# A change to a kernel

A Trainium2 kernel in Tile. Each change is traced through the code before it is run; then its result is given, and at the end why.

## The inputs

From the reference program:

~~~python
D_MODEL = 1024
BATCH = 1
SEQ = 256
DEPTH = 2
DN_ALPHA = (2.0 * DEPTH) ** 0.25
DN_BETA = (8.0 * DEPTH) ** -0.25
LN_EPS = 1e-5
NEG_INF = -1e30
D_FF = 256 * ((8 * D_MODEL // 3 + 255) // 256)
MACARON_WEIGHT = 0.5
CONV_CH = D_MODEL
CONV_WIDTH = 31
SSM_D_INNER = D_MODEL
SSM_HEAD_DIM = 64
SSM_HEADS = SSM_D_INNER // SSM_HEAD_DIM
SSM_GROUPS = 4
SSM_HEADS_PER_GROUP = SSM_HEADS // SSM_GROUPS
SSM_STATE = 128
SSM_CONV_WIDTH = 4
SSM_CHUNK = 256
SSM_CONV_DIM = SSM_D_INNER + 2 * SSM_GROUPS * SSM_STATE
NSA_HEAD_DIM = 64
NSA_HEADS = D_MODEL // NSA_HEAD_DIM
NSA_KV_HEADS = 4
NSA_GQA = NSA_HEADS // NSA_KV_HEADS
CMP_LEN = 32
CMP_STRIDE = 16
CMP_HIDDEN = 2 * NSA_HEAD_DIM
SEL_BLOCK = 64
N_SELECT = 16
WINDOW = 512
Q_BLOCK = 64
FORCED_SCORE = 1e4
ROPE_THETA = 10000.0
N_BRANCH = 3
A_IN = 2 * CONV_CH
B_IN = 2 * SSM_D_INNER + 2 * SSM_GROUPS * SSM_STATE + SSM_HEADS
C_IN = NSA_HEADS * NSA_HEAD_DIM + 6 * NSA_KV_HEADS * NSA_HEAD_DIM + 3 * NSA_HEADS
def setup_inputs(seed=0):
    out = dict(first_inputs(seed))
    for name, value in second_inputs(seed + 1).items():
        if name != "x":
            out[name + "_2"] = value
    return out
def setup_inputs(seed=0):
    import zlib
    import numpy as np
    out = dict(_drawn_inputs(seed))
    spreads = {}
    factors = {'ada_b': 8.0,
     'conv_a_b': 8.0,
     'norm_a_g': 8.0,
     'norm_a_b': 8.0,
     'ssm_conv_b': 8.0,
     'ssm_a_log': 2.668,
     'ssm_d': 6.433,
     'ssm_norm_w': 8.0,
     'cmp_pe_k': 8.0,
     'cmp_pe_v': 8.0,
     'cmp_k_w1': 8.0,
     'cmp_k_w2': 8.0,
     'cmp_v_w1': 4.925,
     'cmp_v_w2': 4.173,
     'norm_mix_2': 3.054,
     'att_q_norm_2': 8.0,
     'att_k_norm_2': 8.0,
     'att_sinks_2': 61.792,
     'm_head_norm_2': 7.019}
    for name, (base, spread) in spreads.items():
        noise = np.random.default_rng([zlib.crc32(name.encode()), seed]).standard_normal(out[name].shape)
        drawn = base * np.exp(spread * noise) if base else spread * noise
        out[name] = __import__('jax').numpy.asarray(drawn.astype(out[name].dtype))
    for name, factor in factors.items():
        out[name] = (out[name] * factor).astype(out[name].dtype)
    return out
~~~

## The kernel

This version passes the check below. Parts that the changes do not touch are left out, as marked.

~~~python
import itertools
import math
from contextlib import ExitStack
import numpy as np
import concourse.bass as bass
import concourse.tile as tile
from concourse import mybir
from concourse._compat import with_exitstack
F32 = mybir.dt.float32
F32R = mybir.dt.float32r
BF16 = mybir.dt.bfloat16
AF = mybir.ActivationFunctionType
# ... lines 13 to 15 left out
P = 128
T = 256
D = 1024
KT = 8
DEPTH = 2
ALPHA = (2.0 * DEPTH) ** 0.25
# ... lines 22 to 26 left out
C_ID = 0
C_CAUS = 128
C_STRICT = 256
C_TCAUS = 384
# ... lines 31 to 48 left out
PC_PEK = PC_SNW + 8
PC_PEV = PC_PEK + 16
# ... lines 51 to 60 left out
DW = D + 32
# ... lines 62 to 75 left out
@with_exitstack
def net_kernel(ctx, tc, a, out, dbg=None):
    nc = tc.nc
    V, S, G, E = nc.vector, nc.scalar, nc.gpsimd, nc.tensor
    const = ctx.enter_context(tc.tile_pool(name="const", bufs=1))
    wraw = ctx.enter_context(tc.tile_pool(name="wraw", bufs=4))
    wsp = ctx.enter_context(tc.tile_pool(name="wsp", bufs=4))
    big = ctx.enter_context(tc.tile_pool(name="big", bufs=1))
    ring = ctx.enter_context(tc.tile_pool(name="ring", bufs=2))
    small = ctx.enter_context(tc.tile_pool(name="small", bufs=2))
    dram = ctx.enter_context(tc.tile_pool(name="dram", bufs=1, space=bass.MemoryType.DRAM))
    p_y = ctx.enter_context(tc.tile_pool(name="p_y", bufs=1, space=PSUM))
    p_mm = ctx.enter_context(tc.tile_pool(name="p_mm", bufs=2, space=PSUM))
    p_tp = ctx.enter_context(tc.tile_pool(name="p_tp", bufs=2, space=PSUM))
    LIVE = 4
    def y_tile(i):
        return p_y.tile([P, 2, 512], F32, tag="y%d" % i, name="y%d" % i)
    def mm_tile():
        return p_mm.tile([P, 512], F32, tag="mm", name="mm")
    def tp_tile():
        return p_tp.tile([P, 512], F32, tag="tp", name="tp")
    def rt(tag, n, bufs, dt=F32):
        return ring.tile([P, n], dt, tag=tag, name=tag, bufs=bufs)
    def bt(tag, n, dt=F32):
        return big.tile([P, n], dt, tag=tag, name=tag)
    def f(ap):
        return ap.bitcast(F32)
    def bc(ap, n):
        return ap.unsqueeze(2).to_broadcast([ap.shape[0], ap.shape[1], n])
    def bm(ap, n):
        return ap.unsqueeze(1).to_broadcast([ap.shape[0], n, ap.shape[1]])
    def tsl(tt):
        return slice(tt * P, (tt + 1) * P)
    cst = const.tile([P, NCONST], F32, name="cst")
    S.dma_start(cst[:, :P], a["consts"][:, :P])
# ... lines 111 to 128 stand in the diff
    def sin_t(tt, n):
        return cst[:, C_SIN + tt * 64:C_SIN + tt * 64 + n]
    def load_half(src, half, raw=None):
        n = max(D, src.shape[-1] // 2)
        if raw is None:
            raw = wraw.tile([P, DW], F32, tag="raw", name="raw")[:, :n]
        state["load"] = nc.sync.dma_start(raw, src[:, half * n:(half + 1) * n])
        return raw
    def split_half(src, half, c, room=None, eng=V):
        raw = load_half(src, half)
        hi, lo = room() if room else (wsp.tile([P, DW], F32R, tag=t, name=t)[:, :raw.shape[-1]] for t in ("hi", "lo"))
        S.activation(hi, raw, AF.Copy)
        eng.tensor_tensor(lo, raw, f(hi), op=ALU.subtract)
        return tuple(x.rearrange("p (k c) -> p k c", c=c) for x in (hi, lo))
    def split(u):
        u.w = split_half(u.ch.src, u.half, u.c, u.early or u.room)
    def spare(i):
        t = bt(("xyh", "xyl", "e8b", "ca")[i], 2 * D, F32R)
        return t[:, :D], t[:, D:]
    def set_early(items):
        units = [it for it in items if isinstance(it, Unit)][:4]
        for i, u in enumerate(units):
            u.early = lambda i=i: spare(i)
        return units
    def split_early(units):
        for u in units:
            split(u)
            yield
    sides = []
    uid = itertools.count()
    def add_side(gen, rate, front=True):
        sides.insert(0 if front else len(sides), [gen, rate, 0.0])
        return gen
    def drain(gen):
        for _ in gen:
# ... lines 164 to 228 left out
    def tt_split(group, body, between, halves=1):
# ... lines 230 to 232 left out
        for j, (ch, half, c) in enumerate(group):
# ... lines 234 to 242 left out
        def second():
            for h in range(halves):
                for j, u in enumerate(held):
# ... lines 246 to 250 left out
        ch, st = Chunk(src), {}
# ... lines 252 to 258 left out
    def proj_rows(srcs, xT, evac, c=512, between=None, psf=None):
        st = {}
# ... lines 261 to 265 left out
        nh = len(group)
        def body(j, tt, _, w):
# ... lines 268 to 272 left out
            if j == nh - 1:
# ... lines 274 to 276 left out
        if between is not None:
            n0 = nh
            items += tt_split(group[:n0], body, between)
        for j in range(n0, nh):
# ... lines 281 to 303 left out
    def new_xT(tag="xT"):
        return tuple(bt(tag + s, KT * T, F32R).rearrange("p (k t) -> p k t", t=T) for s in "hl")
    def rows_to_T(row, tt, xT, k0=0, nk=KT, gcol=None, bcol=None):
        hi, lo = xT
        ts = tsl(tt)
        for q in range(0, nk, 4):
            n = min(4, nk - q)
            ps = tp_tile()
            for j in range(n):
                E.transpose(ps[:, j * P:(j + 1) * P], row[:, (q + j) * P:(q + j + 1) * P], ident)
            pv = ps[:, :n * P].rearrange("p (k t) -> p k t", t=P)
            ks = slice(k0 + q, k0 + q + n)
            if gcol is not None:
                u = rt("t2", 512, 3).rearrange("p (k t) -> p k t", t=P)
                for j in range(n):
                    gc = gcol[:, q + j:q + j + 1]
                    if bcol is None:
                        S.activation(u[:, j], pv[:, j], AF.Copy, scale=gc)
                    else:
                        S.activation(u[:, j], pv[:, j], AF.Identity, scale=gc, bias=bcol[:, q + j:q + j + 1])
                pv = u[:, :n]
            ia = S.activation(hi[:, ks, ts], pv, AF.Copy)
            iv = V.tensor_sub(lo[:, ks, ts], pv, f(hi[:, ks, ts]))
        return iv, ia
    def norm_T(norm, row, tt, xT, gcol, bcol=None):
        hi, lo = xT
# ... lines 330 to 335 left out
        def turn(p):
            tps[p] = tp_tile()[:, :w * P]
            for j in range(w):
                E.transpose(tps[p][:, tsl(j)], row[:, tsl(p * w + j)], ident)
        fill(0)
        turn(0)
        for p in range(n):
# ... lines 343 to 347 left out
            for j in range(w):
# ... lines 349 to 355 left out
                elif bcl is None:
                    S.activation(u[:, j], pv[:, j], AF.Copy, scale=gc)
                else:
                    S.activation(u[:, j], pv[:, j], AF.Identity, scale=gc, bias=bcl)
            ks = slice(p * w, (p + 1) * w)
            ia = S.activation(hi[:, ks, ts], u, AF.Copy)
            iv = V.tensor_sub(lo[:, ks, ts], u, f(hi[:, ks, ts]))
        return iv, ia
    def rsqrt_col(dst, src, scale, eps):
        V.tensor_scalar(dst, src, scale, eps, op0=ALU.mult, op1=ALU.add)
        G.tensor_tensor(dst, dst, mhalf[:, :dst.shape[1]], op=ALU.pow)
    def ln_stats(st, eps=1e-5):
# ... lines 368 to 373 left out
    crow = const.tile([P, D], F32, name="crow")
    growd = dram.tile([DEPTH * 3, D], F32, name="growd")
# ... lines 376 to 379 left out
    def silu_c():
        nc.sync.dma_start(crow[0:1], a["c"])
        for half in range(2):
            tp = tp_tile()
            hs = slice(half * 512, half * 512 + 512)
            E.matmul(tp, ones[0:1, :P], crow[0:1, hs], start=True, stop=True)
# ... lines 386 to 389 left out
        V.scalar_tensor_tensor(raw, raw, 1.0, crow, op0=ALU.mult, op1=ALU.mult, accum_out=col[:, k:k + 1])
    pace = {"after": ()}
    def ada_stream():
        for l, j in [(l, j) for l in range(DEPTH) for j in range(9)][2:]:
            col = const.tile([P, KT], F32, name="mod%d_%d" % (l, j))
# ... lines 395 to 401 left out
            if j % 3 == 2:
                yield
                tp = tp_tile()
                E.transpose(tp[0:KT, :P], col, ident)
                gr = rt("t1", T, 4)[0:KT, :P]
                S.activation(gr, tp[0:KT, :P], AF.Copy, scale=(1.0 if j == 5 else 0.5))
                nc.sync.dma_start(growd[l * 3 + j // 3].rearrange("(k p) -> k p", p=P), gr)
                mods[(l, j, "row")] = True
    def set_pace(r, after=None):
# ... lines 411 to 426 left out
        V.scalar_tensor_tensor(g, sc, 1.0, lg, op0=ALU.add, op1=ALU.mult)
        V.scalar_tensor_tensor(b, sc, 1.0, lb, op0=ALU.add, op1=ALU.mult)
        V.tensor_add(b, b, sh)
        return g, b
    hd = [dram.tile([P, D], F32, name="hd%d" % tt) for tt in range(2)]
    def row_pair():
        return [bt("row%d" % tt, D) for tt in range(2)]
# ... lines 434 to 445 left out
    class Ln:
        def __init__(self, l, i, y, src):
            self.l, self.i, self.y, self.src = l, i, y, src
            self.last = l == DEPTH - 1 and i == 2
# ... lines 450 to 460 left out
        def fetch(self):
            l, i = self.l, self.i
            need((l, 3 * i + 2, "row"))
# ... lines 464 to 467 left out
            late_load(self.grow, growd[l * 3 + i:l * 3 + i + 1].to_broadcast([P, D]))
            self.gr = []
            for q in range(2):
                yield
                self.gr.append(rt("t4", D, 2))
                late_load(self.gr[q], a["lnrow"][l, i, q:q + 1].to_broadcast([P, D]))
        def stats(self, tt):
            r, y = self.rows[tt], self.y[tt]
            st = small.tile([P, 2, 6], F32, tag="bnst", name="bnst")
            with behind(self.ins):
# ... lines 478 to 491 left out
                else:
                    self.norm[tt] = lambda cs: S.activation(r[:, cs], r[:, cs], AF.Identity, scale=rs, bias=nb)
# ... lines 494 to 497 left out
        def residual(self, tts=(0, 1)):
            with behind(self.ins):
                for tt in tts:
# ... lines 501 to 503 left out
                    S.activation(r, r, AF.Copy, scale=ALPHA)
# ... lines 505 to 534 left out
    def rms_norm(row, pre, eps, out, sq, prepare=None):
        ss = small.tile([P, 2], F32, tag="ss", name="ss")
        for half in range(2):
# ... lines 538 to 540 left out
            S.activation(sq[:, hs], row[:, hs], AF.Square, scale=pre / math.sqrt(D), accum_out=ss[:, half:half + 1])
# ... lines 542 to 544 left out
        return lambda cs: V.tensor_scalar(out[:, cs], row[:, cs], rs, pre, op0=ALU.mult, op1=ALU.mult)
# ... lines 546 to 553 left out
    def split_hidden(sg):
        hh, hl = new_hidden()
        sv = sg.rearrange("p (m t) -> p m t", t=T)
        S.activation(hh, sv, AF.Copy)
        V.tensor_sub(hl, sv, f(hh))
        return hh, hl
# ... lines 560 to 576 left out
    def first_hidden(srcs, xT, rows, between, hids):
# ... lines 578 to 581 left out
        def body(j, tt, _, w):
# ... lines 583 to 592 left out
            n = r.shape[1] // T
# ... lines 594 to 598 left out
    def hidden_T(r, tt, hids):
        tp = tp_tile()
        for m in range(2 * len(hids)):
            E.transpose(tp[:, tsl(m)], r[:, tsl(m)], ident)
        for i, hid in enumerate(hids):
            hh, hl = (x[:, :, tsl(tt)] for x in hid)
            tv = tp[:, i * T:(i + 1) * T].rearrange("p (m t) -> p m t", t=P)
            S.activation(hh, tv, AF.Copy)
            V.tensor_sub(hl, tv, f(hh))
# ... lines 608 to 644 left out
    def swiglu(st, ps):
        if not st:
            sg = rt("t2d", 512, 2)
            S.activation(sg, ps, AF.Silu)
            st.append(sg)
# ... lines 650 to 657 left out
    def relu2(st, ps):
        sg = rt("t2d", 512, 2)
        S.activation(sg, ps, AF.Relu)
        S.activation(sg, sg, AF.Square)
        return sg
    def rope_rows(dst, ps, cos, sin, n):
        pp = ps.shape[0]
        t1 = rt("rp", 512, 1).rearrange("p (n d) -> p n d", d=HD)[:pp, :n]
# ... lines 666 to 669 left out
    def stage():
        return rt("stk", 8 * P, 1, F32R).rearrange("p (n c) -> p n c", c=P)
    def stack_q(qrow, g):
        st = stage()
        for tt in range(2):
            row, sv = qrow[:, tt, 4 * g:4 * g + 4], st[:, 4 * tt:4 * tt + 4]
            S.activation(sv[:, :, 0:HD], row, AF.Copy)
            V.tensor_sub(sv[:, :, HD:P], row, f(sv[:, :, 0:HD]))
        yield
        qT = rt("q4", 4 * T, 2, F32R).rearrange("p (h t) -> p h t", t=T)
        for tt in range(2):
            ps = tp_tile()
            for j in range(4):
                E.transpose(ps[:, j * P:(j + 1) * P], f(st[:, 4 * tt + j]), ident)
            S.activation(qT[:, :, tsl(tt)], ps.rearrange("p (h t) -> p h t", t=P), AF.Copy)
        yield qT
    def stack_k(krow, g, nbr):
        st = stage()
        for tt in range(2):
            row, sv = krow[:, tt, :, g], st[:, 4 * tt:4 * tt + 2 * nbr]
            hi, lo = sv[:, 0:nbr], sv[:, nbr:2 * nbr]
            S.activation(hi[:, :, 0:HD], row, AF.Copy)
            S.activation(hi[:, :, HD:P], row, AF.Copy)
            V.tensor_sub(lo[:, :, 0:HD], row, f(hi[:, :, 0:HD]))
            G.tensor_copy(lo[:, :, HD:P], f(lo[:, :, 0:HD]))
        yield
        kT = rt("k4", 4 * T, 2, F32R)[:, :2 * nbr * T].rearrange("p (s b t) -> p s b t", s=2, t=T)
        for tt in range(2):
            ps = tp_tile()
            for j in range(2 * nbr):
                E.transpose(ps[:, j * P:(j + 1) * P], f(st[:, 4 * tt + j]), ident)
            S.activation(kT[:, :, :, tsl(tt)], ps[:, :2 * nbr * P].rearrange("p (s b t) -> p s b t", s=2, t=P), AF.Copy)
        yield kT
    def softplus_log(x, pp, al):
        e, u = al()[:pp], al()[:pp]
        S.activation(e, x, AF.Abs)
        S.activation(e, e, AF.Exp, scale=-1.0)
        yield
        V.tensor_scalar(u, e, LOG1P[-1], None, op0=ALU.mult)
        for n, c in enumerate(reversed(LOG1P[:-1])):
            V.scalar_tensor_tensor(u, u, c, e, op0=ALU.add, op1=ALU.mult)
# ... lines 711 to 723 stand in the diff
        for tt in range(2):
            E.transpose(tp[:, tsl(tt)], stk[:, tsl(tt)], ident)
        S.activation(rows, tp[:, :T].rearrange("p (a b) -> p a b", a=2), AF.Copy)
        return rows
    def quarters():
# ... lines 729 to 745 stand in the diff
        E.matmul(cp[:, 0:T], kk[:, 0:P], qq, start=True, stop=True)
        E.matmul(cp[:, T:T + P], kk[:, P:T], qq[:, P:T], start=True, stop=True)
        cbm = rt("cbm", T + P, 1)
        mk = cst[:, C_CB01:C_CB01 + T]
        V.tensor_mul(cbm[:, 0:T], cp[:, 0:T], mk)
        V.tensor_mul(cbm[:, T:], cp[:, T:T + P], mk[:, 0:P])
        return cbm
    def decayed_sum(yv, sg, xv):
        E.matmul(yv[:, 0], sg[:, 0:P], xv(0), start=True, stop=True)
        E.matmul(yv[:, 1], sg[:, P:T], xv(0), start=True, stop=False)
        E.matmul(yv[:, 1], sg[:, T:], xv(1), start=False, stop=True)
    def att_scores(qT, kT, r0, tt, nbr, sink=None, prev_mask=None):
        nk = (tt + 1) * P
        ps = y_tile(1)
        pv = ps.rearrange("p r (b t) -> p r b t", t=T)[:, :, 0:nbr, 0:nk]
        for r in range(2):
            sv, qv = pv[:, r], qT[:, r0 + r, tsl(tt)]
            E.matmul(sv, qv, kT[:, 0, 0:nbr, 0:nk], start=True, stop=False)
            E.matmul(sv, qv, kT[:, 1, 0:nbr, 0:nk], start=False, stop=False)
            if prev_mask is not None and tt == 1:
                E.matmul(sv[:, :, 0:P], identb, bm(prev_mask, nbr), start=False, stop=False)
            E.matmul(sv[:, :, tsl(tt)], identb, bm(caus_b, nbr), start=False, stop=True)
        mx = small.tile([P, 2, 2], F32, tag="amx", name="amx")[:, :, 0:nbr]
        V.tensor_reduce(mx, pv, axis=AX.X, op=ALU.max)
        neg = small.tile([P, 2, 2], F32, tag="aneg", name="aneg")[:, :, 0:nbr]
        if sink is None:
            V.tensor_scalar(neg, mx, -0.125, None, op0=ALU.mult)
        else:
            sk = sink.unsqueeze(2)
            V.scalar_tensor_tensor(neg, mx, 0.125, sk, op0=ALU.mult, op1=ALU.max)
            V.tensor_scalar(neg, neg, -1.0, None, op0=ALU.mult)
        sums = small.tile([P, 2, 2], F32, tag="asum", name="asum", bufs=3)[:, :, 0:nbr]
        pr = rt("t4", D, 2).rearrange("p (r b t) -> p r b t", r=2, t=T)[:, :, 0:nbr, 0:nk]
        for r in range(2):
            for b in range(nbr):
                S.activation(pr[:, r, b], pv[:, r, b], AF.Exp, scale=0.125, bias=neg[:, r, b:b + 1],
                             accum_out=sums[:, r, b:b + 1])
        if sink is not None:
            es = small.tile([P, 2, 1], F32, tag="aes", name="aes")
            V.tensor_add(es, neg, sk)
            S.activation(es, es, AF.Exp)
            V.tensor_add(sums, sums, es)
        return pr, sums
    def att_transpose(pr, tt, nbr):
        pTs = []
        n = 2 * nbr
        for kt in range(tt + 1):
            tp = tp_tile()
            for r in range(2):
                for b in range(nbr):
                    E.transpose(tp[:, tsl(r * nbr + b)], pr[:, r, b, tsl(kt)], ident)
            pT = rt("t2", 512, 3)[:, :n * P]
            S.activation(pT, tp[:, :n * P], AF.Copy)
# ... lines 799 to 804 left out
    def compress(l, st, i):
        pc = pcols[l]
        z = st["z"]
        c0 = (PC_PEK, PC_PEV)[i]
        blk = rt("t4", D, 2)[:, :960].rearrange("p (j h n) -> p j h n", h=4, n=NCMP)
        for j in range(16):
            S.activation(blk[:, j], z[:, :, bass.ds(2 * j, NCMP, step=16)], AF.Identity, bias=pc[:, c0 + j:c0 + j + 1])
# ... lines 812 to 814 left out
        ps = tp_tile()[:, :60]
# ... lines 816 to 818 left out
        S.activation(x, ps, AF.Copy)
        S.activation(u, ps, AF.Square)
        yield
        V.tensor_scalar(u, u, 0.044715, 1.0, op0=ALU.mult, op1=ALU.add)
        V.tensor_mul(u, u, x)
        S.activation(u, u, AF.Tanh, scale=math.sqrt(2.0 / math.pi))
        yield
        V.scalar_tensor_tensor(u, u, 1.0, x, op0=ALU.add, op1=ALU.mult)
        if i == 0:
            V.tensor_scalar(u, u, 0.5, None, op0=ALU.mult)
            yield
            tp = tp_tile()
# ... lines 831 to 835 left out
            yield
            tp2 = tp_tile()
            E.transpose(tp2[:, 0:60], kst[0:60].rearrange("p a b -> p (a b)"), ident[0:60, 0:60])
            kc = bt("kc", T)[:, 0:60]
            S.activation(kc, tp2[:, 0:60], AF.Copy)
            st["kc"] = kc
        else:
            rep = rt("t2", 512, 3).rearrange("p (g r n) -> p g r n", g=4, r=4)
            G.memset(rep, 0.0)
            V.tensor_scalar(rep[:, :, :, 0:NCMP],
                            u.rearrange("p (h n) -> p h n", n=NCMP).unsqueeze(2).to_broadcast([P, 4, 4, NCMP]),
                            0.5, None, op0=ALU.mult)
            yield
            tp = tp_tile()
            for g in range(4):
                E.matmul(tp[:, g * HD:(g + 1) * HD], rep[:, g].rearrange("p r n -> p (r n)"),
                         pc[:, PC_W2V:PC_W2V + HD], start=True, stop=True)
            vc = bt("vc", T)
            S.activation(vc, tp[:, :T], AF.Copy)
            st["vc"] = vc
        yield
    def small_project(l, st, ps):
        pc = pcols[l]
        al = quarters()
        stk, gt = al(), al()
        G.memset(stk, 0.0)
        it = S.activation(gt[64:112], ps[64:112, :T], AF.Tanh, scale=0.5)
        V.tensor_scalar(stk[64:112], gt[64:112], 0.5, 0.5, op0=ALU.mult, op1=ALU.add)
        x = gt[0:16]
        S.activation(x, ps[0:16, :T], AF.Identity, bias=pc[0:16, PC_DTB:PC_DTB + 1])
        for lp in softplus_log(x, 16, al):
            yield
        V.scalar_tensor_tensor(stk[0:16], x, 0.0, lp, op0=ALU.max, op1=ALU.add)
        an = small.tile([P, 1], F32, tag="an", name="an")
        with behind([it]):
            S.activation(an[0:16], pc[0:16, PC_ALG:PC_ALG + 1], AF.Exp)
        da, acs = al()[0:16], al()[0:16]
# ... lines 873 to 879 stand in the diff
    def cmp_scores(st, qT, g, tt):
        gate = st["rows"][:, tt, 64:112].rearrange("p (h b) -> p h b", b=3)[:, 4 * g:4 * g + 4, 0]
        sp = tp_tile()[:, :60]
        for r in range(4):
            E.matmul(sp[:, r * NCMP:(r + 1) * NCMP], f(qT[:, r, tsl(tt)]), st["kc"][:, g * NCMP:(g + 1) * NCMP],
                     start=True, stop=True)
        sc = rt("t1", T, 4)[:, :60].rearrange("p (h n) -> p h n", n=NCMP)
        madd = cst[:, C_CMPADD + tt * NCMP:C_CMPADD + (tt + 1) * NCMP]
        m01 = cst[:, C_CMP01 + tt * NCMP:C_CMP01 + (tt + 1) * NCMP]
        V.scalar_tensor_tensor(sc, sp.rearrange("p (h n) -> p h n", n=NCMP), 0.125, bm(madd, 4), op0=ALU.mult, op1=ALU.add)
        mx = small.tile([P, 4], F32, tag="cmx", name="cmx")
        V.tensor_reduce(mx, sc, axis=AX.X, op=ALU.max)
        V.tensor_sub(sc, sc, bc(mx, NCMP))
        S.activation(sc, sc, AF.Exp)
        pcp = rt("t1", T, 4)[:, :P].rearrange("p (r n) -> p r n", n=32)
        G.memset(pcp, 0.0)
        V.tensor_reduce(mx, sc, axis=AX.X, op=ALU.add)
        V.reciprocal(mx, mx)
        V.tensor_mul(mx, mx, gate)
        V.tensor_mul(sc, sc, bc(mx, NCMP))
        V.tensor_mul(pcp[:, :, 0:NCMP], sc, bm(m01, 4))
        return pcp
    def cmp_transpose(pcp):
        tp = tp_tile()[:, :P]
        E.transpose(tp, pcp.rearrange("p r n -> p (r n)"), ident)
        pcT = rt("pct", P, 2)
        S.activation(pcT, tp, AF.Copy)
        return pcT
    def nsa_values(st, g, tt, rp, pTs, sums, pcT, orow):
        h0 = 4 * g + 2 * rp
        gates = st["rows"][:, tt, 64:112].rearrange("p (h b) -> p h b", b=3)
        vb = rt("t1", T, 4)[:, :P].rearrange("p (r d) -> p r d", d=HD)
        blk = cst[:, C_BLK + rp * P:C_BLK + (rp + 1) * P].rearrange("p (r d) -> p r d", d=HD)
        G.tensor_tensor(vb, blk, bm(st["vc"][:, g * HD:(g + 1) * HD], 2), op=ALU.mult)
        o = tp_tile()
# ... lines 915 to 925 left out
    def pipeline(prep, units, scores, values, out):
# ... lines 927 to 938 left out
        for k, (g, tt, rp) in enumerate(units):
# ... lines 940 to 982 left out
        yield from pipeline(prep, [(g, tt, rp) for g in range(4) for tt in range(2) for rp in range(2)],
                            scores, values, outp)
    def conv_side(l, st):
# ... lines 986 to 988 left out
        for i in range(4):
# ... lines 990 to 993 left out
            for m in range(2):
                k = 2 * i + m
                av = st["av"][i][:, m * T:(m + 1) * T]
                S.activation(ca[:, k], av, AF.Identity, scale=caw[:, k, 30:31], bias=cab[:, k:k + 1])
# ... lines 998 to 1006 left out
    def conv_items(l, i, xTf, st):
# ... lines 1008 to 1010 left out
        def gate(ps):
            force(st["conv_gen"], lambda: st["conv"] >= i - 1)
            t = rt("av", 512, 2)
            S.activation(t, ps, AF.Tanh, scale=0.5)
            V.scalar_tensor_tensor(t, t, 1.0, hold["v"], op0=ALU.add, op1=ALU.mult)
            S.activation(t, t, AF.Copy, scale=0.5)
            st["av"][i] = t
        return proj_cols(a["wval"][l, i], xTf, val) + proj_cols(a["wgt"][l, i], xTf, gate)
    def conv_norm(l, st):
        ca = st["ca"]
        rows = row_pair()
        st["crow"] = rows
        for tt in range(2):
            tps = []
            for q in range(2):
                tp = tp_tile()
                for j in range(4):
                    E.transpose(tp[:, tsl(j)], ca[:, q * 4 + j, tsl(tt)], ident)
# ... lines 1029 to 1035 left out
            for q in range(2):
                S.activation(rows[tt][:, q * 512:(q + 1) * 512], tps[q], AF.Identity, scale=rs, bias=nb)
            yield
    def conv_operand(l, st, xa, tt):
        pc = pcols[l]
        nag, nab = pc[:, PC_NAG:PC_NAG + 8], pc[:, PC_NAB:PC_NAB + 8]
        row = st["crow"][tt]
        for q in range(2):
            tp = tp_tile()
            sv, th = (rt("t2", 512, 3).rearrange("p (k t) -> p k t", t=P) for _ in range(2))
            for j in range(4):
                k = q * 4 + j
                E.transpose(tp[:, tsl(j)], row[:, tsl(k)], ident)
            for j in range(4):
                k = q * 4 + j
                S.activation(sv[:, j], tp[:, tsl(j)], AF.Identity, scale=nag[:, k:k + 1], bias=nab[:, k:k + 1])
            S.activation(th, sv, AF.Tanh, scale=0.5)
            V.scalar_tensor_tensor(th, th, 1.0, sv, op0=ALU.add, op1=ALU.mult)
            ks = slice(q * 4, q * 4 + 4)
            hi, lo = xa[0][:, ks, tsl(tt)], xa[1][q][:, :, tsl(tt)]
            S.activation(hi, th, AF.Copy, scale=0.5)
            V.scalar_tensor_tensor(lo, th, 0.5, f(hi), op0=ALU.mult, op1=ALU.subtract)
            yield
    def ssm_conv(l, ps, ks):
        pc = pcols[l]
        cw = pc[:, PC_SCW:PC_SCW + 64].rearrange("p (k w) -> p k w", w=4)
        cb = pc[:, PC_SCB:PC_SCB + 16]
        ac, t = rt("sac", 512, 2), rt("sth", 512, 1)
        for m in range(2):
            k = ks[m]
            pv, av = ps[:, m * T:(m + 1) * T], ac[:, m * T:(m + 1) * T]
            S.activation(av, pv, AF.Identity, scale=cw[:, k, 3:4], bias=cb[:, k:k + 1])
            for j in range(3):
                s = 3 - j
                V.scalar_tensor_tensor(av[:, s:T], pv[:, 0:T - s], cw[:, k, j:j + 1], av[:, s:T],
                                       op0=ALU.mult, op1=ALU.add)
        S.activation(t, ac, AF.Tanh, scale=0.5)
        S.activation(ac, ac, AF.Copy, scale=0.5)
        V.scalar_tensor_tensor(ac, t, 1.0, ac, op0=ALU.add, op1=ALU.mult)
        return ac
    def ssm_items(l, g, xTf, st):
        def bcev(ps):
            force(st["ssd_gen"], lambda: st["ssd_in"] >= g)
            st["bc", g] = ssm_conv(l, ps, (8 + g, 12 + g))
        def xsev(ps):
            st["xs", g] = ssm_conv(l, ps, (2 * g, 2 * g + 1))
        return proj_cols(a["wbc"][l, g], xTf, bcev) + proj_cols(a["wxs"][l, g], xTf, xsev)
    def ssd_side(l, st):
        dsk = small.tile([P, 16], F32, tag="dsk", name="dsk")
        late_load(dsk, a["dskip"][l:l + 1].to_broadcast([P, 16]))
        yrow = row_pair()
        st["yrow"] = yrow
        for g in range(4):
# ... lines 1089 to 1095 stand in the diff
            tp = tp_tile()
            for tt in range(2):
                for j in range(2):
                    E.transpose(tp[:, tsl(2 * tt + j)], xg[:, j * T + tt * P:j * T + (tt + 1) * P], ident)
            for tt in range(2):
                tv = tp[:, tt * T:(tt + 1) * T].rearrange("p (h d) -> p h d", d=HD)
                V.tensor_mul(xdt[:, tt], tv, bc(rows[:, tt, hs], HD))
                V.tensor_mul(yrow[tt][:, cs].rearrange("p (h d) -> p h d", d=HD), tv, bc(dsk[:, hs], HD))
            st["ssd_in"] = g + 1
# ... lines 1105 to 1111 stand in the diff
                    for tt in range(2):
                        ys = yrow[tt][:, (4 * g + r - 1) * HD:(4 * g + r) * HD]
                        V.tensor_add(ys, ys, yv[:, tt])
                prev = sg
                yield
            st["ssd"] = g + 1
    def ssm_gate(st, half, tt, ps):
        cs = slice(half * 512, (half + 1) * 512)
        force(st["ssd_gen"], lambda: st["ssd"] >= 2 * half + 2)
        t = rt("t2d", 512, 2)
        S.activation(t, ps, AF.Tanh, scale=0.5)
        V.scalar_tensor_tensor(t, t, 1.0, ps, op0=ALU.add, op1=ALU.mult)
        ys = st["yrow"][tt][:, cs]
        V.tensor_mul(ys, ys, t)
    def gated(t, py, mg, k, mode, xo):
        mv = mg[:, k:k + 2].rearrange("p k t -> p (k t)")
        if mode == "first":
            V.scalar_tensor_tensor(mv, t, 1.0, py, op0=ALU.add, op1=ALU.mult)
            return
        V.scalar_tensor_tensor(t, t, 1.0, py, op0=ALU.add, op1=ALU.mult)
        V.tensor_add(mv, mv, t)
        if mode == "last":
            hi, lo = (xo[x][k // 4][:, k % 4:k % 4 + 2].rearrange("p k t -> p (k t)") for x in "hl")
            S.activation(hi, mv, AF.Copy, scale=0.5)
            V.scalar_tensor_tensor(lo, mv, 0.5, f(hi), op0=ALU.mult, op1=ALU.subtract)
    def merge_items(wg, wy, xTf, xyf, mgf, mode, xo, nk=KT, xk=0, pre=None):
        items = []
        for i in range(4):
            st = {}
            def gev(ps, st=st):
                st["t"] = rt("t2d", 512, 2)
                S.activation(st["t"], ps, AF.Tanh, scale=0.5)
            def yev(ps, st=st, i=i):
                gated(st["t"], ps, mgf(), 2 * i, mode, xo)
            gi = proj_cols(wg[i], xTf, gev)
            if pre and i < 2:
# ... lines 1148 to 1169 left out
    def out_items(wo, xo, nxt):
        y = {}
        nx = nxt(y)
        def op(k):
            return lambda: tuple([None] * k + [xo[s][k // 4][:, k % 4]] for s in "hl")
# ... lines 1175 to 1185 left out
    def mixer1(l, src, nxt):
        st = {"av": {}, "conv": 0, "ssd_in": 0, "ssd": 0}
# ... lines 1188 to 1194 left out
        def kv_evac(br):
            def ev(tt, ps):
                kv = ps.rearrange("p (h d) -> p h d", d=HD)
                S.activation(st["vrow"][:, tt, br], kv[:, 4:8], AF.Copy)
# ... lines 1199 to 1207 left out
        def kc_evac(i):
            def ev(ps):
# ... lines 1210 to 1215 left out
                for hh in range(2):
                    hv = pv[hh * HD:(hh + 1) * HD]
                    S.activation(zv[0:HD, :, hh], hv, AF.Copy)
                    S.activation(zv[HD:P, :, hh, 0:T - 1], hv[:, :, 1:T], AF.Copy)
# ... lines 1220 to 1258 left out
        def conv_ops():
            yield from conv_norm(l, st)
            hi = bt("ca", KT * T, F32R).rearrange("p (k t) -> p k t", t=T)
            lo = [bt(t, n, F32R)[:, :4 * T].rearrange("p (k t) -> p k t", t=T) for t, n in (("zc", 4 * T), ("vrow", 1040))]
            for tt in range(2):
                yield from conv_operand(l, st, (hi, lo), tt)
            xy["a"] = (hi, [lo[k // 4][:, k % 4] for k in range(KT)])
# ... lines 1266 to 1297 left out
        items += m_b[:10] + [conv_end] + m_b[10:]
        o_items, nx = out_items(a["wo"][l], xo, nxt)
        n = 10
        items += [lambda: xo.update(xo_tiles())] + m_a[:n] + [lambda: start_fetch(nx)] + m_a[n:]
        items.insert(len(items) - 7, lambda: early(nx, 2, 0.5))
        return items + o_items, nx
    def norm_rope(dst, ps, tt, n, gain):
        sq = rt("t2", 512, 3).rearrange("p (n d) -> p n d", d=HD)[:, :n]
        S.activation(sq, ps, AF.Square)
        ss = small.tile([P, 8], F32, tag="hss", name="hss")[:, :n]
        V.tensor_reduce(ss, sq, axis=AX.X, op=ALU.add)
        rsqrt_col(ss, ss, 1.0 / HD, 1e-6)
        V.tensor_mul(dst, ps, bm(gain, n))
        yield
        V.tensor_mul(dst, dst, bc(ss, HD))
        cos = bm(cst[:, C_COS2 + tt * 16:C_COS2 + tt * 16 + 16], n)
        sin = cst[:, C_SIN2 + tt * 16:C_SIN2 + tt * 16 + 16]
        t1 = small.tile([P, 8, 16], F32, tag="pr1", name="pr1")[:, :n]
        V.tensor_mul(t1[:, :, 0:8], dst[:, :, 8:16], bm(sin[:, 0:8], n))
        V.tensor_mul(t1[:, :, 8:16], dst[:, :, 0:8], bm(sin[:, 8:16], n))
        V.tensor_mul(dst[:, :, 0:16], dst[:, :, 0:16], cos)
        V.tensor_add(dst[:, :, 0:16], dst[:, :, 0:16], t1)
        yield
    def mlstm_gates(l, st, ps):
        gb, gf = (qcols[l][0:4, QC_GB + j:QC_GB + j + 1] for j in range(2))
        area = bt("ca", 2 * D)
        cuts = iter(range(8))
        def al():
            i = next(cuts) * T
            return area[:, i:i + T]
        stk, ix, fx = al(), al()[0:4], al()[0:4]
        G.memset(stk, 0.0)
        S.activation(ix, ps[0:4, :T], AF.Identity, bias=gb)
        S.activation(fx, ps[0:4, T:], AF.Identity, bias=gf)
        for lp in softplus_log(fx, 4, al):
            yield
        V.scalar_tensor_tensor(lp, fx, 0.0, lp, op0=ALU.min, op1=ALU.subtract)
        bs, mx = al()[0:4], al()[0:4]
        V.tensor_tensor_scan(bs, ones[0:4], lp, 0.0, op0=ALU.mult, op1=ALU.add)
        V.tensor_sub(stk[0:4], ix, bs)
        V.tensor_tensor_scan(mx, ones[0:4], stk[0:4], 0.0, op0=ALU.mult, op1=ALU.max)
# ... lines 1339 to 1345 stand in the diff
        yield
    def swa_side(l, st, xc):
        orow = {}
        def prep(g):
            for qT in stack_q(st["qrow"], g):
                yield
            for kT in stack_k(st["krow"], g, 1):
                if kT is None:
                    yield
            yield qT, kT
        def scores(ops, g, tt, rp):
            h0 = 4 * g + 2 * rp
            pr, sums = att_scores(ops[0], ops[1], 2 * rp, tt, 1, sink=st["sink"][:, h0:h0 + 2], prev_mask=strict_b)
            return pr, sums, 1, None
        def values(g, tt, rp, pTs, sums, extra):
            if rp == 0:
                orow[0] = rt("aor", T, 2).rearrange("p (h d) -> p h d", d=HD)
            o = tp_tile()
            att_values(o, pTs, tt, 1, lambda b, kt: st["vrow"][:, kt, g])
            cf = small.tile([P, 2], F32, tag="cf2", name="cf2")
            V.reciprocal(cf, sums.rearrange("p r b -> p (r b)"))
            V.tensor_mul(orow[0][:, 2 * rp:2 * rp + 2], o[:, 0:P].rearrange("p (r d) -> p r d", d=HD), bc(cf, HD))
        def outp(g, tt):
            rows_to_T(orow[0].rearrange("p h d -> p (h d)"), tt, xc(), k0=2 * g, nk=2)
        yield from pipeline(prep, [(g, tt, rp) for g in range(2) for tt in range(2) for rp in range(2)],
# ... lines 1371 to 1384 stand in the diff
                yp = tp_tile()[:, :260].rearrange("p (a c) -> p a c", a=2)
                decayed_sum(yp, prev, lambda tt: vm[:, tt, p])
                hs = tsl(p)
                den = small.tile([P, 2], F32, tag="den", name="den")
                ss = small.tile([P, 2], F32, tag="mss", name="mss")
                sq = rt("t1", T, 4)
                S.activation(den, yp[:, :, P], AF.Abs)
                V.tensor_max(den, den, rows[:, :, 32 + p])
                V.reciprocal(den, den)
                for tt in range(2):
                    V.tensor_scalar(hm[tt][:, hs], yp[:, tt, 0:P], den[:, tt:tt + 1], None, op0=ALU.mult)
                    S.activation(sq[:, 0:P], hm[tt][:, hs], AF.Square, accum_out=ss[:, tt:tt + 1])
                rsqrt_col(ss, ss, 1.0 / P, 1e-6)
                yield
                for tt in range(2):
                    V.scalar_tensor_tensor(hm[tt][:, hs], hm[tt][:, hs], ss[:, tt:tt + 1], so[:, tt, hs],
                                           op0=ALU.mult, op1=ALU.mult)
            prev = sg
            yield
        for tt in range(2):
            rows_to_T(hm[tt], tt, xm(), k0=4, nk=4, gcol=qcols[l][:, QC_MH:QC_MH + 4])
            yield
    def mixer2(l, src, nxt):
        st = {}
        xy, xo = {}, {}
        xTf = lambda: src.xT
        def begin():
            rg = small.tile([P, 136], F32, tag="qgain", name="qgain", bufs=1)
            late_load(rg, a["qrow"][l:l + 1].to_broadcast([P, 136]))
            st.update(qg=rg[:, 0:64], kg=rg[:, 64:128], sink=rg[:, 128:136])
            st["krow"] = bt("kc", T).rearrange("p (a b h d) -> p a b h d", a=2, b=1, d=HD)
            st["vrow"] = bt("vc", T).rearrange("p (a h d) -> p a h d", a=2, d=HD)
            st["qrow"] = bt("grow", D).rearrange("p (a h d) -> p a h d", a=2, d=HD)
        def rotate(gen):
            next(gen)
            st["rot"] = st.get("rot", []) + [add_side(gen, 0.5)]
        def kv_evac(tt, ps):
# ... lines 1422 to 1424 left out
            S.activation(st["if"][:, tt], ps[:, T:T + 8], AF.Copy)
            S.activation(st["vrow"][:, tt], kv[:, 2:4], AF.Copy)
# ... lines 1427 to 1429 left out
        def if_turn():
            tp = tp_tile()
            for j in range(2):
                for tt in range(2):
                    E.transpose(tp[0:4, j * T + tt * P:j * T + (tt + 1) * P], st["if"][:, tt, 4 * j:4 * j + 4], ident)
            st["sm"] = add_side(mlstm_gates(l, st, tp), 1.0)
        def qk_evac(i):
            def ev(ps):
                if i == 0:
                    st["qk"] = bt("zc", 4 * T).rearrange("p (h t) -> p h t", t=T)
                S.activation(st["qk"][:, 2 * i:2 * i + 2], ps.rearrange("p (m t) -> p m t", t=T), AF.Copy,
                             scale=(0.125 if i == 0 else 1.0))
            return ev
        def v_evac(tt, ps):
            if tt == 0:
                st["vm"] = bt("vrow", 1040).rearrange("p (a h c) -> p a h c", a=2, h=4)
                G.memset(st["vm"][:, :, :, P:], 1.0)
            S.activation(st["vm"][:, tt, :, 0:P], ps.rearrange("p (h d) -> p h d", d=P), AF.Copy)
        def o_evac(tt, ps):
            if tt == 0:
                st["so"] = bt("e4", D).rearrange("p (a c) -> p a c", a=2)
            S.activation(st["so"][:, tt], ps, AF.Tanh, scale=0.5)
            V.tensor_scalar(st["so"][:, tt], st["so"][:, tt], 0.5, 0.5, op0=ALU.mult, op1=ALU.add)
# ... lines 1453 to 1460 left out
        def ga_evac(i):
            def ev(ps):
                if i == 0:
                    st["ga"] = bt("ca", 2 * D)
                S.activation(st["ga"][:, i * 512:(i + 1) * 512], ps, AF.Tanh, scale=0.5)
# ... lines 1466 to 1485 left out
        qk = proj_cols(a["wqkm"][l, 0], xTf, qk_evac(0)) + proj_cols(a["wqkm"][l, 1], xTf, qk_evac(1))
        n = 1
        items += qk[:n] + [if_turn] + qk[n:]
# ... lines 1489 to 1501 left out
    class First:
        def __init__(self):
            self.pre = []
        def start(self, cols, rows, hids):
# ... lines 1506 to 1510 left out
            sh, sc = (const.tile([P, KT], F32, name="mod0_%d" % j) for j in range(2))
            hi, lo = self.xT = new_xT()
# ... lines 1513 to 1527 left out
            def operand(q):
# ... lines 1529 to 1531 left out
                S.activation(u[:, 0], xt[:, k], AF.Identity, scale=sc[:, k:k + 1], bias=sh[:, k:k + 1])
                k += 1
                V.tensor_scalar(u[:, 1], xt[:, k], sc[:, k:k + 1], sh[:, k:k + 1], op0=ALU.mult, op1=ALU.add)
                ia = S.activation(hi[:, ks], u, AF.Copy)
                iv = V.tensor_sub(lo[:, ks], u, f(hi[:, ks]))
                self.ins = (iv, ia)
            for h in range(2):
                ys = y_tile(h).rearrange("p a c -> p (a c)")
                for k in range(4):
                    for tt in range(2):
                        E.transpose(ys[:, k * T + tt * P:k * T + (tt + 1) * P], self.rows[tt][:, tsl(4 * h + k)], ident)
                for k in (0, 2):
                    S.activation(xt[:, 4 * h + k:4 * h + k + 2], ys[:, k * T:(k + 2) * T].rearrange("p (k t) -> p k t", t=T),
                                 AF.Copy)
            ps = [[tp_tile(), tp_tile()], [mm_tile(), mm_tile()]]
# ... lines 1547 to 1551 left out
            for q in range(4):
# ... lines 1553 to 1555 left out
                for c in range(NFIRST):
# ... lines 1557 to 1560 left out
                    for c0, tt, r in late:
                        hidden_T(r, tt, [hids[c0]])
# ... lines 1563 to 1566 left out
            self.finish = lambda: [hidden_T(r, tt, [hids[c0]]) for c0, tt, r in late]
            for u in self.pre:
                split(u)
        def residual(self):
            load_constants()
            load_pcol(0)
            with behind(self.ins):
                for tt in range(2):
                    S.activation(self.rows[tt], self.rows[tt], AF.Copy, scale=ALPHA)
    prog = []
    cur = First()
    def ffn_section(cols, down, nj, act, rows, nxt, tiles):
# ... lines 1579 to 1581 left out
        us = [i for i, it in enumerate(items) if isinstance(it, Unit)]
# ... lines 1583 to 1589 left out
    def mixer_section(fn, l, nxt, tiles=0.0):
# ... lines 1591 to 1593 left out
        if tiles:
            units = [i for i, it in enumerate(items) if isinstance(it, Unit)]
# ... lines 1596 to 1604 left out
    for l in range(DEPTH):
# ... lines 1606 to 1663 left out
    for l in range(DEPTH):
# ... lines 1665 to 1672 left out
        if l + 1 < DEPTH:
# ... lines 1674 to 1678 left out
        if l + 1 < DEPTH:
# ... lines 1680 to 1682 left out
def _pack_w(w, c=256):
    k, m = w.shape
    v = w.reshape(k // P, P, m // c, c // P, P).transpose(2, 1, 3, 0, 4)
    return np.ascontiguousarray(v).reshape(m // c, P, (k // P) * c)
def _pack_k(w):
    k, c = w.shape
# ... lines 1689 to 1699 left out
def _pack_x2(w):
    k, m = w.shape
    return np.ascontiguousarray(w.reshape(k // 256, 2, P, m).transpose(0, 2, 1, 3)).reshape(k // 256, P, 2 * m)
def _pack_x4(w):
    k, n = w.shape
# ... lines 1705 to 1707 left out
def _consts():
# ... lines 1709 to 1711 left out
    c[:, C_ID:C_ID + P] = np.eye(P, dtype=f4)
    c[:, C_CAUS:C_CAUS + P] = np.where(i[None, :] <= i[:, None], 0.0, NEG)
    c[:, C_STRICT:C_STRICT + P] = np.where(i[None, :] > i[:, None], 0.0, NEG)
    c[:, C_TCAUS:C_TCAUS + P] = np.where(i[None, :] >= i[:, None], 0.0, NEG)
# ... lines 1716 to 1742 left out
def _layout(d):
    f4 = np.float32
    L = DEPTH
# ... lines 1746 to 1756 left out
    b0, c0, g0 = 2048, 2048 + 3088, 2048 + 3088 + 2608
# ... lines 1758 to 1767 left out
    o["wq"] = pk(_pack_x4, wi[:, :, c0:c0 + 1024])
    o["wkc"] = pk(_pack_w, wi[:, :, c0 + 1024:c0 + 1536])
    o["wkv"] = pk(_pack_x4, wi[:, :, c0 + 1536:c0 + 2560]).reshape(L, 2, 2, P, 2048)
# ... lines 1771 to 1823 left out
def _build(arrays, dbg_shapes=None):
    import concourse.bacc as bacc
    nc = bacc.Bacc("TRN2", target_bir_lowering=False, num_devices=1, dynamic_dma_scratch_size=2048)
    args = {k: nc.dram_tensor("in_%s_dram" % k, v.shape, mybir.dt.from_np(v.dtype), kind="ExternalInput").ap()
# ... lines 1828 to 1841 left out
~~~

## The check

Each version is built for the chip and then run in the instruction-level simulator with its race detector on. The run must end, and the outputs must be finite and agree with the reference within bounds. A version can fail by a data race, a semaphore race, a deadlock, NaN or inf, wrong values, a read of memory that it has not written, or a refusal by the build. The simulator fills memory that was never written with NaN and refuses most reads of bytes that still belong to an earlier tile. Tile gives a tile its slot at its first write; tiles of one tag take their slots in the order in which the code first writes them, while other ready work may be reordered; a deadlock over slots is found when the kernel is built.

## Change 1, to the kernel above

~~~diff
--- before.py
+++ after.py
@@ -111,18 +111,16 @@
     adb = const.tile([P, DEPTH, 72], F32, name="adb")
     lncols = const.tile([P, DEPTH, 48], F32, name="lncols")
     ident = cst[:, C_ID:C_ID + P]
-    identr = const.tile([P, 16], F32R, name="identr")
-    V.tensor_copy(identr, ident[:, 0:16])
     ones = const.tile([P, T], F32, name="ones")
     V.memset(ones, 1.0)
     mhalf = const.tile([P, 8], F32, name="mhalf")
     V.memset(mhalf, -0.5)
-    masks = const.tile([P, 4, P], BF16, name="masks")
-    identb, caus_b, strict_b, tcaus_b = (masks[:, i] for i in range(4))
+    masks = const.tile([P, 3, P], BF16, name="masks")
+    identb, caus_b, strict_b = (masks[:, i] for i in range(3))
     def load_constants():
         late_load(lncols, a["lncol"])
         late_load(cst[:, P:], a["consts"][:, P:])
-        for i, c0 in enumerate((C_ID, C_CAUS, C_STRICT, C_TCAUS)):
+        for i, c0 in enumerate((C_ID, C_CAUS, C_STRICT)):
             V.tensor_copy(masks[:, i], cst[:, c0:c0 + P])
     def cos_t(tt, n):
         return cst[:, C_COS + tt * 64:C_COS + tt * 64 + n]
@@ -711,13 +709,15 @@
             if n == 5:
                 yield
         yield u
-    def split_row(x, pp):
-        t = rt("ahl", 2 * (T + P), 1, F32R).rearrange("p (a c) -> p a c", a=2)
-        hi, lo = t[0:pp, 0], t[0:pp, 1]
-        S.activation(hi[:, 0:T], x, AF.Copy)
-        V.tensor_sub(lo[:, 0:T], x, f(hi[:, 0:T]))
-        V.tensor_copy(t[0:pp, :, T:], f(t[0:pp, :, P:T]))
-        return hi, lo
+    decd = [dram.tile([16, T], F32, name="decd%d" % i) for i in range(4)]
+    def keep_rows(st, x, i):
+        st["dec"] = decd[i][0:x.shape[0]]
+        S.dma_start(st["dec"], x)
+    def decay_rows(st, h):
+        t = rt("dec", 2 * T, 3)
+        for j in range(2):
+            S.dma_start(t[:, j * T:(j + 1) * T], st["dec"][h + j:h + j + 1].to_broadcast([P, T]))
+        st["dec", h], st["dec", h + 1] = t[:, 0:T], t[:, T:]
     def to_rows(stk):
         rows = rt("smrow", 2 * P, 1).rearrange("p (a c) -> p a c", a=2)
         tp = tp_tile()
@@ -729,17 +729,11 @@
         ts = [rt("t4", D, 2) for _ in range(2)]
         it = iter([t[:, i * T:(i + 1) * T] for t in ts for i in range(4)])
         return lambda: next(it)
-    def decay(h, hl, nh, brow, cbm):
-        sp = tp_tile()[:, :T + P]
-        sel = identr[0:nh, h:h + 1].to_broadcast([nh, P])
-        E.matmul(sp, sel, hl[0], start=True, stop=False)
-        E.matmul(sp, sel, hl[1], start=False, stop=False)
-        E.matmul(sp[:, 0:P], identb, tcaus_b, start=False, stop=False)
-        E.matmul(sp[:, T:T + P], identb, tcaus_b, start=False, stop=True)
+    def decay(row, brow, cbm):
         sg = rt("seg", T + P, 2)
-        S.activation(sg[:, 0:T], sp[:, 0:T], AF.Exp, bias=brow[:, 0])
-        S.activation(sg[:, T:], sp[:, T:], AF.Exp, bias=brow[:, 1])
-        V.tensor_mul(sg, sg, cbm)
+        S.activation(sg[:, 0:T], row, AF.Exp, bias=brow[:, 0])
+        S.activation(sg[:, T:], row[:, P:T], AF.Exp, bias=brow[:, 1])
+        V.scalar_tensor_tensor(sg, sg, 2.0, cbm, op0=ALU.min, op1=ALU.mult)
         return sg
     def causal_pairs(kk, qq):
         cp = tp_tile()
@@ -873,7 +867,7 @@
         V.tensor_scalar(da, stk[0:16], an[0:16], -1.0, op0=ALU.mult, op1=ALU.mult)
         V.tensor_tensor_scan(acs, ones[0:16], da, 0.0, op0=ALU.mult, op1=ALU.add)
         S.activation(stk[32:48], acs, AF.Copy, scale=-1.0)
-        st["hl"] = split_row(acs, 16)
+        keep_rows(st, acs, l)
         yield
         st["rows"] = to_rows(stk)
         yield
@@ -1089,7 +1083,9 @@
             while ("xs", g) not in st:
                 yield
             bcT, xg = st["bc", g], st["xs", g]
-            rows, hl = st["rows"], st["hl"]
+            rows = st["rows"]
+            for j in range(0, 4, 2):
+                decay_rows(st, 4 * g + j)
             cbm = causal_pairs(bcT[:, 0:T], bcT[:, T:])
             xdt = rt("xdt", 512, 1).rearrange("p (a h d) -> p a h d", a=2, d=HD)
             hs, cs = slice(4 * g, 4 * g + 4), slice(g * T, (g + 1) * T)
@@ -1105,7 +1101,8 @@
             yield
             prev = None
             for r in range(5):
-                sg = decay(4 * g + r, hl, 16, rows[:, :, 32 + 4 * g + r:33 + 4 * g + r], cbm) if r < 4 else None
+                h = 4 * g + r
+                sg = decay(st["dec", h], rows[:, :, 32 + h:33 + h], cbm) if r < 4 else None
                 if prev is not None:
                     yv = tp_tile()[:, :P].rearrange("p (a c) -> p a c", a=2)
                     decayed_sum(yv, prev, lambda tt: xdt[:, tt, r - 1])
@@ -1339,7 +1336,7 @@
         V.tensor_add(bs, bs, mx)
         S.activation(stk[32:36], bs, AF.Exp, scale=-1.0)
         V.tensor_scalar(mx, mx, -1.0, None, op0=ALU.mult)
-        st["hl"] = split_row(mx, 4)
+        keep_rows(st, mx, DEPTH + l)
         yield
         yield
         st["rows"] = to_rows(stk)
@@ -1371,14 +1368,17 @@
                             scores, values, outp)
     def mlstm_side(l, st, xm):
         hm = row_pair()
-        qk, vm, rows, hl, so = st["qk"], st["vm"], st["rows"], st["hl"], st["so"]
+        qk, vm, rows, so = st["qk"], st["vm"], st["rows"], st["so"]
+        for j in range(0, 4, 2):
+            decay_rows(st, j)
+        yield
         prev = None
         for h in range(5):
             sg = None
             if h < 4:
                 pb = (h % 2) * HD
                 cbm = causal_pairs(qk[pb:pb + HD, 2 + h // 2], qk[pb:pb + HD, h // 2])
-                sg = decay(h, hl, 4, rows[:, :, h:h + 1], cbm)
+                sg = decay(st["dec", h], rows[:, :, h:h + 1], cbm)
             if prev is not None:
                 yield
                 p = h - 1
~~~

### Trace

1. Hunks in order.
 - Constants: `identr` (F32R, [P,16]) goes. `masks` shrinks from 4 to 3 slices, so `tcaus_b` goes, and the load loop has three trips.
 - `split_row` (tag "ahl") is replaced by four DRAM tiles `decd`, `keep_rows` and `decay_rows` (tag "dec", 2*T fp32, bufs 3).
 - `decay` loses its four matmuls and its "tp" PSUM tile. It takes a broadcast row, and the multiply becomes min 2.0 then mult.
 - `small_project`: `keep_rows(st, acs, l)`.
 - `ssd_side`: two `decay_rows` calls per group, and the call of `decay` is changed.
 - `mlstm_gates`: `keep_rows(st, mx, DEPTH + l)`.
 - `mlstm_side`: two `decay_rows` calls, one more `yield`, and the call of `decay` is changed.

2. Constants. The printed readers of `masks` are `identb` and `caus_b` in `att_scores` and `strict_b` in `swa_side`. The loop `enumerate((C_ID, C_CAUS, C_STRICT))` fills indices 0, 1, 2, which match `identb, caus_b, strict_b`. No printed reader of `identr`, `tcaus_b` or `st["hl"]` is left. The left-out lines cannot be judged.

3. Does each block of `sg` get the same row as before? The old `hi` held columns 0..255 of x, then columns 128..255 again. The new code uses `row` for `sg[:, 0:T]` with `brow[:, 0]`, and `row[:, P:T]` for `sg[:, T:]` with `brow[:, 1]`. Shapes are [P,256] and [P,128], so `sg` totals 384 = T+P. The arithmetic is row(t) + bias(s), with full fp32 in place of a hi/lo sum. The two forms agree.

4. Is the causal mask lost? The old code added NEG through `tcaus_b` on columns 0:P and T:T+P. The new one relies on `cbm`. In `causal_pairs`, `cbm[:, 0:T]` is multiplied by `mk` and `cbm[:, T:]` by `mk[:, 0:P]`, with `mk` at C_CB01; by its name and use this is the 0/1 mask. The definition of its values in `_consts` is left out. The old code already multiplied by this same `cbm`, so kept entries are unaffected, and the masked ones need mask value 0.

5. What does an entry with s > t hold before the multiply? In the SSD, `da` is stk times an times -1, so it is at most 0 and `acs` falls. acs(t) - acs(s) is then positive and can be large. `ssm_a_log` is scaled by 2.668 and passed through Exp, so sums over 88 are plausible, and Exp then gives +inf. A plain mult would make inf*0 = NaN. The new line is `V.scalar_tensor_tensor(sg, sg, 2.0, cbm, op0=ALU.min, op1=ALU.mult)`: min(inf, 2) = 2, then 2*0 = 0. Row and bias are finite, so no inf-inf occurs and Exp gets no NaN. The inf lives only in scratch "seg" between two instructions. Outputs must be finite; whether a scratch inf is itself objected to cannot be told from the printed lines. This remains a risk.

6. Does the clamp at 2 touch entries that count? For the SSD with s <= t, acs(t)-acs(s) <= 0, so the value is at most 1. For the mLSTM, `mx` is the running max of `stk[0:4]` = ix - bs, then negated. Row(t) + stk(s) = stk(s) - max up to t <= 0 for s <= t. Rounding of the transpose copy cannot bring 1 near 2. For keys 0..127 and t 128..255 every entry is causal. The clamp is idle wherever `cbm` is nonzero.

7. DRAM round trip. `keep_rows` sets `st["dec"] = decd[i][0:x.shape[0]]`: 16 rows for acs, 4 rows for mx, partitions from 0, 256 columns, same dtype. Indices are l = 0,1 and DEPTH+l = 2,3, so each tile is written once, under the distinct names "decd%d", in the manner of `hd`. The reads `st["dec"][h + j:h + j + 1].to_broadcast([P, T])` are [1,256] to [128,256]; a source may repeat. Could a read start before the write lands? The Trainium skill's DMA page says that one queue does not order a read after a write, and that the completion semaphore does. Both accesses go through a pool tile, so Tile records the read-after-write and emits that wait. `growd` is written by DMA and broadcast-read in the same way.

8. Row indices. SSD group 0: `decay_rows(st, 0)` and `(st, 2)` create keys ("dec",0..3). Group 3: calls at 12 and 14 read rows 12..15 of 16. With r = 4 and g = 3, h is 16, but the conditional expression does not evaluate `st["dec", 16]`. mLSTM: calls at 0 and 2 read rows 0..3 of 4, and h = 4 skips the block. The string key "dec" and the tuple keys do not collide.

9. Is `st["dec"]` set before use? In `small_project`, `keep_rows` runs before `st["rows"] = to_rows(stk)`. `ssd_side` read `st["rows"]` at this place before, and "dec" exists by then. `mlstm_side` reads `st["rows"]` first, and `mlstm_gates` sets "dec" two yields earlier.

10. Slots of "dec", 3 buffers. Group 0 takes slots 0 and 1. Group 1 writes its first tile in slot 2, and its second in slot 0. The readers of slot 0 are the Exps of r = 0,1 in group 0, all coded before. Group 2 takes slots 1 and 2, whose readers were coded in groups 0 and 1. Every release depends on earlier code only. These DMAs sit on the Activation queue and could wait there for Exps that stand ahead of them, which is no cycle. Two DMAs fill disjoint halves of one tile, and the tile is read whole only by halves. No read of unwritten bytes arises.

11. Lifetime of the sources. `acs` is a quarter of a "t4" tile and `mx` a quarter of "ca". The DMA is a tracked reader, and later writers of those slots wait for it. In `mlstm_gates`, `mx` is negated before `keep_rows` and no printed line rewrites it afterwards. A longer hold on "t4" ends by itself, since for its data the DMA waits only for `acs`.

12. PSUM loses one "tp" tile per head, so pressure falls. In `decay` the new operands are all in SBUF, and both inputs of the VectorE op start at partition 0. `min` as op0 already appears in `mlstm_gates`. The bias is [P,1], as before.

13. Space: "dec" adds 3*2048 = 6144 B. "ahl" frees 3072, `masks` 256 and `identr` 64 B. Net growth is 2752 B per partition. The total cannot be formed from the printed lines.

14. The additional `yield` in `mlstm_side` only moves work one turn later. How that side is started and drained is left out.

15. Forecast: a pass is likely. The riskiest new access is the broadcast read of `decd` straight after its DMA write, closed by Tile's tracking of `st["dec"]`. The riskiest arithmetic is the unmasked Exp, closed by `op0=ALU.min` before the mult. Remaining doubts are the scratch inf and 2752 B of SBUF.

Verdict before the run: it passes the check (chance of passing: 77 in 100).

### Result

The version produced NaN or inf.

~~~text
NonfiniteError: dt.float32@dec_3273_set:[[512, 128], [1, 256]]_acted has 7698 nonfinite elements, 23.492431640625%
~~~

## Trying a fix

Step 5 named it. `dec_3273_set`, step 512, count 256, is half of a "dec" tile entering the first Exp; 7698 of its 32768 results overflow, under the 8128 pairs s > t. The `min` comes too late; both Exps need bounded arguments.

~~~diff
--- before.py
+++ after.py
@@ -732,7 +732,8 @@
     def decay(row, brow, cbm):
         sg = rt("seg", T + P, 2)
-        S.activation(sg[:, 0:T], row, AF.Exp, bias=brow[:, 0])
-        S.activation(sg[:, T:], row[:, P:T], AF.Exp, bias=brow[:, 1])
-        V.scalar_tensor_tensor(sg, sg, 2.0, cbm, op0=ALU.min, op1=ALU.mult)
+        V.tensor_scalar(sg[:, 0:T], row, brow[:, 0], 0.0, op0=ALU.add, op1=ALU.min)
+        V.tensor_scalar(sg[:, T:], row[:, P:T], brow[:, 1], 0.0, op0=ALU.add, op1=ALU.min)
+        S.activation(sg, sg, AF.Exp)
+        V.tensor_mul(sg, sg, cbm)
         return sg
     def causal_pairs(kk, qq):
~~~

Each Exp argument is now at most 0, so its result is at most 1, and the 0/1 mask in `cbm` removes the clamped entries. Kept entries are at most 0 apart from rounding, so the clamp leaves them. `rms_norm` already pairs a column scalar with an immediate. No tile is added; the build got past space and slots. What remains is a fault later in the run that the early stop hid. Chance of passing: 85 in 100.

The patched version passed the check.

The run confirms that adding the bias and clamping at 0 before one Exp leaves no inf in either block of `sg`, though the message had reported only the first Exp; the patched version was not run on a chip. It cures the fault and keeps the DRAM rows and the dropped matmuls. It gives up the fused min and mult and the two separate Exps. That `cbm` zeroes the clamped entries rests on a mask in left-out lines. Neither the SSD nor the mLSTM was tested alone, and the message does not name which of them made the inf.

## Why change 1 failed

The deciding rule comes from the check and the run's message: an inf that an activation such as Exp makes in an intermediate fails the run, even where the next instruction would remove it. Before the change, `tcaus_b` was added in PSUM on columns 0:P and T:T+P ahead of the Exps, so masked entries reached them with a hugely negative argument and came out as 0.

On a chip, min(inf, 2)·0 is 0 by arithmetic, if `cbm` is 0 there, so likely only the checker objects; not run.

The trace in hindsight. Step 5 found the fault and then set it aside: "whether a scratch inf is itself objected to cannot be told from the printed lines". The check lists NaN or inf among the ways to fail, apart from wrong values and without limiting it to the outputs, so an inf in "seg" should have weighed heavily. Step 15 called the unmasked Exp "closed by `op0=ALU.min` before the mult", although that line acts on a value already written. It then left the scratch inf as a doubt beside 2752 B of SBUF and gave 77.

Step 4 asked whether `cbm` still masks the product, not what the lost NEG had done for the Exp.

Step 5 also looked at the SSD alone. In the mLSTM, stk(s) minus the running max up to t is likewise not bounded above for s > t, and no step asked about it; the clamp in `decay` covers both sides. Steps 7, 8 and 10, on the DRAM order, row indices and slots, hold. Step 11 has one slip without effect: `mx` is T = 256 of the 2·D = 2048 columns of "ca", an eighth and not a quarter.

To carry over. When a change moves a mask or clamp from before an Exp to after it, bound the Exp's argument over the masked entries too. Under this check an inf that an activation such as Exp makes fails at that instruction, even if the next one removes it.
